# Rebalancing SBUF slots and the layer-0 MLP phase: conditioning sums, position tables, hidden-activation chains and second-matmul batching

A Trainium2 kernel in Tile, reviewed for correctness before it was run.

## The reference

~~~python
import jax
import jax.numpy as jnp
from jax import lax
import numpy as np
D_MODEL = 1024
BATCH = 1
SEQ = 512
DEPTH = 2
GRID_W = 64
CTX_LEN = 256
N_RET_HEADS = 4
RET_HEAD_DIM = 128
N_GLA_HEADS = 4
GLA_KEY_DIM = 64
GLA_VAL_DIM = 128
GLA_GATE_RANK = 16
GLA_GATE_NORM = 16.0
D_FF = 4 * D_MODEL
CHUNK = 64
ROPE_BASE = 10000.0
LN2 = 0.6931471805599453
EPS = 1e-6
RET_W = N_RET_HEADS * RET_HEAD_DIM
GLA_K = N_GLA_HEADS * GLA_KEY_DIM
GLA_V = N_GLA_HEADS * GLA_VAL_DIM
MIX_W = RET_W + GLA_V
IN_SPLITS = (RET_W, RET_W, RET_W, RET_W, GLA_K, GLA_K, GLA_V, GLA_V, GLA_GATE_RANK, GLA_GATE_RANK)
IN_W = 4 * RET_W + 2 * GLA_K + 2 * GLA_V + 2 * GLA_GATE_RANK
kernel_name = 'hybrid_retention_gla_dit_block'
def rmsnorm(x, g):
    xf = x.astype(jnp.float32)
    y = xf * lax.rsqrt(jnp.mean(xf * xf, axis=-1, keepdims=True) + EPS)
    return (y * g.astype(jnp.float32)).astype(x.dtype)
def head_layernorm(o):
    of = o.astype(jnp.float32)
    mu = jnp.mean(of, axis=-1, keepdims=True)
    var = jnp.mean(jnp.square(of - mu), axis=-1, keepdims=True)
    return ((of - mu) * lax.rsqrt(var + EPS)).astype(o.dtype)
def modulate(h, shift, scale):
    return h * (1.0 + scale) + shift
def to_heads(t, n_heads):
    b, l, _ = t.shape
    return t.reshape(b, l, n_heads, -1).transpose(0, 2, 1, 3)
def from_heads(t):
    b, h, l, d = t.shape
    return t.transpose(0, 2, 1, 3).reshape(b, l, h * d)
def grid_positions(n_rows):
    row = jnp.repeat(jnp.arange(n_rows), GRID_W).astype(jnp.float32)
    col = jnp.tile(jnp.arange(GRID_W), n_rows).astype(jnp.float32)
    return row, col
def rotary_2d(t, row_pos, col_pos):
    d = t.shape[-1]
    half = d // 2
    nf = half // 2
    inv = ROPE_BASE ** (-jnp.arange(nf, dtype=jnp.float32) / nf)
    def rot(u, p):
        ang = p[:, None] * inv[None, :]
        cos, sin = jnp.cos(ang), jnp.sin(ang)
        u1, u2 = u[..., :nf], u[..., nf:]
        return jnp.concatenate([u1 * cos - u2 * sin, u1 * sin + u2 * cos], axis=-1)
    tf = t.astype(jnp.float32)
    out = jnp.concatenate([rot(tf[..., :half], row_pos), rot(tf[..., half:], col_pos)], axis=-1)
    return out.astype(t.dtype)
def chunked_gated_linear_attention(q, k, v, log_a, s0, strict):
    b_, h_, l_, _ = q.shape
    dv = v.shape[-1]
    n_chunks = l_ // CHUNK
    f32 = jnp.float32
    def blocks(t):
        return t.astype(f32).reshape(b_, h_, n_chunks, CHUNK, t.shape[-1]).transpose(2, 0, 1, 3, 4)
    qs, ks, vs, gs = blocks(q), blocks(k), blocks(v), blocks(log_a)
    mask = jnp.tril(jnp.ones((CHUNK, CHUNK), dtype=bool), -1 if strict else 0)
    def step(s, blk):
        qc, kc, vc, gc = blk
        cum = jnp.cumsum(gc, axis=-2)
        cum_last = cum[..., -1:, :]
        q_dec = qc * jnp.exp(cum)
        k_inv = kc * jnp.exp(-cum)
        k_end = kc * jnp.exp(cum_last - cum)
        scores = jnp.where(mask, jnp.einsum('bhtd,bhsd->bhts', q_dec, k_inv), 0.0)
        o = jnp.einsum('bhts,bhsv->bhtv', scores, vc) + jnp.einsum('bhtd,bhdv->bhtv', q_dec, s)
        s_new = jnp.exp(cum_last[..., 0, :])[..., :, None] * s + jnp.einsum('bhsd,bhsv->bhdv', k_end, vc)
        return s_new, o
    s_fin, o = lax.scan(step, s0.astype(f32), (qs, ks, vs, gs))
    o = o.transpose(1, 2, 0, 3, 4).reshape(b_, h_, l_, dv)
    return o.astype(v.dtype), s_fin
def bidirectional_scan(lat_in, ctx_in):
    q, k, v, a_f, a_b = lat_in
    cq, ck, cv, ca_f, ca_b = ctx_in
    b_, h_, _, dk = q.shape
    dv = v.shape[-1]
    zero = jnp.zeros((b_, h_, dk, dv), jnp.float32)
    def flip(t):
        return jnp.flip(t, axis=2)
    c_f, s_f = chunked_gated_linear_attention(cq, ck, cv, ca_f, zero, False)
    x_f, _ = chunked_gated_linear_attention(q, k, v, a_f, s_f, False)
    c_b, s_b = chunked_gated_linear_attention(flip(cq), flip(ck), flip(cv), flip(ca_b), zero, True)
    x_b, _ = chunked_gated_linear_attention(flip(q), flip(k), flip(v), flip(a_b), s_b, True)
    return x_f + flip(x_b), c_f + flip(c_b)
def project_in(h, w_in):
    offsets = np.cumsum(np.array(IN_SPLITS))[:-1].tolist()
    return jnp.split(h @ w_in, offsets, axis=-1)
def gla_log_gate(d, up, ub):
    return jax.nn.log_sigmoid((d @ up + ub).astype(jnp.float32)) / GLA_GATE_NORM
def hybrid_mixer(h, hc, w_in, ret_decay, gate_up, gate_b, gla_norm_g, row_pos, col_pos, need_ctx):
    lat = project_in(h, w_in)
    cx = project_in(hc, w_in)
    log_gamma = jnp.log1p(-jnp.exp(ret_decay.astype(jnp.float32)))
    def retention_inputs(parts, rotate):
        q = to_heads(parts[0], N_RET_HEADS) * (RET_HEAD_DIM ** -0.5)
        k = to_heads(parts[1], N_RET_HEADS)
        if rotate:
            q = rotary_2d(q, row_pos, col_pos)
            k = rotary_2d(k, row_pos, col_pos)
        v = to_heads(parts[2], N_RET_HEADS)
        shape = q.shape[:3] + (1,)
        a_f = jnp.broadcast_to(log_gamma[0][None, :, None, None], shape)
        a_b = jnp.broadcast_to(log_gamma[1][None, :, None, None], shape)
        return q, k, v, a_f, a_b
    def gla_inputs(parts):
        q = to_heads(parts[4], N_GLA_HEADS) * (GLA_KEY_DIM ** -0.5)
        k = to_heads(parts[5], N_GLA_HEADS)
        v = to_heads(parts[6], N_GLA_HEADS)
        a_f = to_heads(gla_log_gate(parts[8], gate_up[0], gate_b[0]), N_GLA_HEADS)
        a_b = to_heads(gla_log_gate(parts[9], gate_up[1], gate_b[1]), N_GLA_HEADS)
        return q, k, v, a_f, a_b
    r_lat, r_ctx = bidirectional_scan(retention_inputs(lat, True), retention_inputs(cx, False))
    g_lat, g_ctx = bidirectional_scan(gla_inputs(lat), gla_inputs(cx))
    def merge(r, g, parts):
        ret = from_heads(head_layernorm(r)) * jax.nn.silu(parts[3])
        gla = from_heads(rmsnorm(g, gla_norm_g)) * jax.nn.silu(parts[7])
        return jnp.concatenate([ret, gla], axis=-1)
    y_lat = merge(r_lat, g_lat, lat)
    y_ctx = merge(r_ctx, g_ctx, cx) if need_ctx else None
    return y_lat, y_ctx
def squared_relu_mlp(h, w1, w2):
    return jnp.square(jax.nn.relu(h @ w1)) @ w2
def setup_inputs(seed: int = 0) -> dict:
    key = jax.random.key(seed)
    ks = jax.random.split(key, 17)
    f32 = jnp.float32
    def nrm(k, shape, s):
        return jax.random.normal(k, shape, f32) * s
    heads = jnp.arange(N_RET_HEADS, dtype=f32)
    base = jnp.stack([-(5.0 + heads) * LN2, -(5.5 + heads) * LN2], axis=0)
    ret_decay = base[None] + nrm(ks[8], (DEPTH, 2, N_RET_HEADS), 0.01)
    return {
        'x': nrm(ks[0], (BATCH, SEQ, D_MODEL), 1.0),
        'c': nrm(ks[1], (BATCH, D_MODEL), 1.0),
        'ctx': nrm(ks[2], (BATCH, CTX_LEN, D_MODEL), 1.0),
        'c_ctx': nrm(ks[3], (D_MODEL,), 1.0),
        'ada_w': nrm(ks[4], (DEPTH, D_MODEL, 6 * D_MODEL), 0.5 * D_MODEL ** -0.5),
        'ada_b': nrm(ks[5], (DEPTH, 6 * D_MODEL), 0.02),
        'norm1_g': 1.0 + nrm(ks[6], (DEPTH, D_MODEL), 0.02),
        'w_in': nrm(ks[7], (DEPTH, D_MODEL, IN_W), D_MODEL ** -0.5),
        'ret_decay': ret_decay,
        'gla_gate_up': nrm(ks[9], (DEPTH, 2, GLA_GATE_RANK, GLA_K), GLA_GATE_RANK ** -0.5),
        'gla_gate_b': nrm(ks[10], (DEPTH, 2, GLA_K), 0.1),
        'gla_norm_g': 1.0 + nrm(ks[11], (DEPTH, GLA_VAL_DIM), 0.02),
        'w_out': nrm(ks[12], (DEPTH, MIX_W, D_MODEL), MIX_W ** -0.5),
        'norm2_g': 1.0 + nrm(ks[13], (DEPTH, D_MODEL), 0.02),
        'w_mlp1': nrm(ks[14], (DEPTH, D_MODEL, D_FF), D_MODEL ** -0.5),
        'w_mlp2': nrm(ks[15], (DEPTH, D_FF, D_MODEL), D_FF ** -0.5),
        'final_g': 1.0 + nrm(ks[16], (D_MODEL,), 0.02),
    }
def reference(x, c, ctx, c_ctx, ada_w, ada_b, norm1_g, w_in, ret_decay, gla_gate_up, gla_gate_b,
              gla_norm_g, w_out, norm2_g, w_mlp1, w_mlp2, final_g):
    n_rows = x.shape[1] // GRID_W
    row_pos, col_pos = grid_positions(n_rows)
    silu_c = jax.nn.silu(c)
    silu_cc = jax.nn.silu(c_ctx)
    for layer in range(DEPTH):
        need_ctx = layer < DEPTH - 1
        mod_x = silu_c @ ada_w[layer] + ada_b[layer]
        mod_c = silu_cc @ ada_w[layer] + ada_b[layer]
        sh1, sc1, g1, sh2, sc2, g2 = [m[:, None, :] for m in jnp.split(mod_x, 6, axis=-1)]
        csh1, csc1, cg1, csh2, csc2, cg2 = jnp.split(mod_c, 6, axis=-1)
        hx = modulate(rmsnorm(x, norm1_g[layer]), sh1, sc1)
        hc = modulate(rmsnorm(ctx, norm1_g[layer]), csh1, csc1)
        mx, mc = hybrid_mixer(hx, hc, w_in[layer], ret_decay[layer], gla_gate_up[layer], gla_gate_b[layer],
                              gla_norm_g[layer], row_pos, col_pos, need_ctx)
        x = x + g1 * (mx @ w_out[layer])
        hx = modulate(rmsnorm(x, norm2_g[layer]), sh2, sc2)
        x = x + g2 * squared_relu_mlp(hx, w_mlp1[layer], w_mlp2[layer])
        if need_ctx:
            ctx = ctx + cg1 * (mc @ w_out[layer])
            hc = modulate(rmsnorm(ctx, norm2_g[layer]), csh2, csc2)
            ctx = ctx + cg2 * squared_relu_mlp(hc, w_mlp1[layer], w_mlp2[layer])
    return rmsnorm(x, final_g)
_drawn_inputs = setup_inputs
def setup_inputs(seed=0):
    import zlib
    import numpy as np
    out = dict(_drawn_inputs(seed))
    spreads = {}
    factors = {'norm1_g': 5.214,
     'gla_gate_b': 6.107,
     'gla_norm_g': 8.0,
     'norm2_g': 4.362,
     'final_g': 2.843}
    for name, (base, spread) in spreads.items():
        noise = np.random.default_rng([zlib.crc32(name.encode()), seed]).standard_normal(out[name].shape)
        drawn = base * np.exp(spread * noise) if base else spread * noise
        out[name] = jnp.asarray(drawn.astype(out[name].dtype))
    for name, factor in factors.items():
        out[name] = (out[name] * factor).astype(out[name].dtype)
    return out
~~~

## The kernel before

This version passed the check below.

Parts that the change does not touch are left out, as marked.

~~~python
from contextlib import ExitStack
import numpy as np
import concourse.bass as bass
import concourse.tile as tile
from concourse import mybir
from concourse._compat import with_exitstack
F32 = mybir.dt.float32
F32R = mybir.dt.float32r
U8 = mybir.dt.uint8
AF = mybir.ActivationFunctionType
ALU = mybir.AluOpType
AX = mybir.AxisListType
P = 128
D = 1024
KK = D // P
LAT, CTX = 512, 256
T = LAT + CTX
NCH = T // P
DEPTH = 2
NH = 4
FF = 4096
EPS = 1e-6
GATE_NORM = 16.0
RET_SCALE = 128 ** -0.5
GLA_SCALE = 64 ** -0.5
UTS = (4, 4)
WCOL = 1024
NSLOT = 47
NSPL = 5
NRAW = 4
AHEAD = 4
LOADS = 6
class Item:
    def __init__(self, name, fn, slabs=(), deps=(), ahead=AHEAD):
        self.name, self.fn, self.slabs, self.deps, self.ahead = name, fn, list(slabs), list(deps), ahead
class Chains:
    WIDTH = 3
    def __init__(self):
        self.live, self.queued, self.todo = [], [], []
    def start(self, gen):
        self.live.append(Chain(gen))
        self.live[-1].step()
# ... lines 43 to 46 left out
    def tick(self):
# ... lines 48 to 50 left out
        self.queued = [c for c in self.queued if not c.done]
        if self.todo and len(self.queued) < self.WIDTH:
            self.queued.append(self.todo.pop(0))
            self.queued[-1].step()
# ... lines 55 to 60 left out
class Chain:
    def __init__(self, gen):
        self.gen, self.done = gen, False
    def step(self):
        if not self.done:
            try:
                next(self.gen)
            except StopIteration:
                self.done = True
class Act:
    def __init__(self, hi, lo):
        self.hi, self.lo, self.made = hi, lo, []
    def ready(self, chains, t0, t1):
        for a, b, c in self.made:
            if a < t1 and t0 < b:
                chains.finish(c)
SCHEDULE = """
# ... lines 78 to 104 left out
def build(ctx: ExitStack, tc, a):
# ... lines 106 to 108 left out
    const = ctx.enter_context(tc.tile_pool(name="const", bufs=1))
    wraw = ctx.enter_context(tc.tile_pool(name="wraw", bufs=NRAW))
    wspl = ctx.enter_context(tc.tile_pool(name="wspl", bufs=NSPL))
    mp = ctx.enter_context(tc.tile_pool(name="mp", bufs=NSLOT))
    wsum = ctx.enter_context(tc.tile_pool(name="wsum", bufs=1))
    tmp_pool = ctx.enter_context(tc.tile_pool(name="tmp", bufs=6))
    sp = ctx.enter_context(tc.tile_pool(name="small", bufs=2))
    dram = ctx.enter_context(tc.tile_pool(name="dram", bufs=1, space=bass.MemoryType.DRAM))
    ps = ctx.enter_context(tc.tile_pool(name="ps", bufs=7, space=bass.MemoryType.PSUM))
    psa = ctx.enter_context(tc.tile_pool(name="psa", bufs=1, space=bass.MemoryType.PSUM))
    ch = Chains()
    def bank(name):
        return ps.tile([P, 512], F32, tag="ps", name=name)
    def work(name, dt=F32):
        return mp.tile([P, T], dt, tag="m", name=name)
    def temp(name):
        return tmp_pool.tile([P, LAT], F32, tag="t", name=name)
# ... lines 126 to 133 left out
    ALLG = [(0, LAT), (LAT, T)]
    LATG = [(0, LAT)]
    CG = [(0, 4), (4, 6)]
    def load_const(name, shape, queue=nc.sync):
        t = const.tile(shape, F32, name=f"c_{name}")
# ... lines 139 to 156 left out
    spill = [dram.tile([P, LAT], F32, name=f"spill{kk}") for kk in range(KK)]
    ones_d = const.tile([P, P], F32, name="ones_d")
    nc.vector.memset(ones_d, 1.0 / D)
    epst = const.tile([P, 1], F32, name="epst")
    nc.vector.memset(epst, EPS)
    cs = const.tile([P, KK, 32], F32, name="cs")
    nc.vector.memset(cs, 0.0)
    ca = sp.tile([P, 2 * KK], F32, name="ca", bufs=1)
# ... lines 165 to 168 left out
    cb = sp.tile([P, 2 * KK], F32, name="cb", bufs=1)
# ... lines 170 to 174 left out
    class Slab:
# ... lines 176 to 179 left out
        def load(self):
            self.raw = wraw.tile([P, WCOL], F32, tag="raw", name=f"raw_{self.name}")
            nc.sync.dma_start(self.raw, self.src)
            self.held = 1
        def split(self):
            self.held = 0
            self.hi = wspl.tile([P, WCOL], F32R, tag="hi", name=f"hi_{self.name}")
            self.lo = wspl.tile([P, WCOL], F32R, tag="lo", name=f"lo_{self.name}")
            nc.scalar.copy(self.hi, self.raw)
            self.engine.tensor_sub(self.lo, self.raw, f32(self.hi))
    class Pair:
        class Part:
# ... lines 192 to 200 left out
            def split(self):
                if self.i < 3:
                    self.hi = wspl.tile([P, WCOL], F32R, tag="hi", name=f"hi{self.i}_{self.pair.name}")
                    self.lo = wspl.tile([P, WCOL], F32R, tag="lo", name=f"lo{self.i}_{self.pair.name}")
                else:
                    self.hi = wsum.tile([P, WCOL // 2], F32R, tag="hi", name=f"hi3_{self.pair.name}")
                    self.lo = wsum.tile([P, WCOL // 2], F32R, tag="lo", name=f"lo3_{self.pair.name}")
# ... lines 208 to 215 left out
        def load(self):
            self.raw = []
            for i, src in enumerate(self.srcs):
                self.raw.append(wraw.tile([P, WCOL], F32, tag="raw", name=f"raw_{self.name}_{i}"))
# ... lines 220 to 240 left out
    class RankSlab(Slab):
        def split(self):
            self.held = 0
            self.hi = wspl.tile([P, WCOL], F32R, tag="hi", name=f"hi_{self.name}")
# ... lines 245 to 247 left out
    mod = [const.tile([P, 2, 48], F32, name=f"mod{l}") for l in range(DEPTH)]
    def ada_finish(l, pt, tiles, n, fold=1):
        m = 32 * fold * len(tiles)
        row = temp(f"adarow_{l}_{tiles[0]}")
        nc.scalar.copy(row[0:m, 0:n], pt[0:m, 0:n])
        yield
        yield
        tt = bank(f"adat_{l}_{tiles[0]}")
        for j in range(n // P):
            nc.tensor.transpose(tt[:, j * P : j * P + m], row[0:m, j * P : (j + 1) * P], ident[0:m, 0:m])
        yield
        src = tt.rearrange("p (j c m) -> p j c m", j=4, c=4)
        for i in range(fold * len(tiles)):
            f = tiles[i % len(tiles)]
            dst = mod[l][:, :, f : f + n // P]
            nc.vector.tensor_tensor(
                dst, src[:, 0 : n // P, i, 0:2].rearrange("p j v -> p v j"),
                dst if i >= len(tiles) else rep(adab[:, l, f : f + n // P], 2), op=ALU.add,
            )
    def ada_step(state, l, g, kk):
        if kk == 0:
            state["pt"] = psa.tile([P, 512], F32, tag="psa", name=f"ada_{l}_{g}")
# ... lines 270 to 273 left out
        for c in range(4):
            nc.tensor.matmul(
                pt[32 * c : 32 * c + 32, :], cs[:, kk, :], w[c // 2][:, (c % 2) * 512 : (c % 2 + 1) * 512],
                start=(kk == 0), stop=(kk == KK - 1),
            )
        if kk == KK - 1:
            state["end", l, g] = ch.start(ada_finish(l, pt, [16 * g + 4 * c for c in range(4)], 512))
    def ada_load(l, g, kk):
        ws = []
        for i in range(2):
            w = wraw.tile([P, WCOL], F32, tag="raw", name=f"adaw_{l}_{g}_{kk}_{i}")
            c0 = g * 2048 + i * WCOL
            nc.sync.dma_start(w, a["ada_w"][l, kk * P : (kk + 1) * P, c0 : c0 + WCOL])
            ws.append(w)
        return ws
# ... lines 289 to 293 left out
            ada_step(ada_state, l, g, kk)
            if ada_queue:
                ada_state["w"] = ada_load(*ada_queue[0])
    def ada_drain(l, g):
        while any(q[:2] == (l, g) for q in ada_queue):
            ada_next()
        ch.finish(ada_state["end", l, g])
    onehot = const.tile([P, 2, 32], F32, name="onehot")
    nc.vector.memset(onehot, 0.0)
    for v in range(2):
        nc.vector.memset(onehot[:, v, v : v + 1], 1.0)
    def ada_sums(l):
        acc = [work(f"adaacc_{l}_{i}") for i in range(3)]
        todo = [(u, kk) for u in range(6 * D // T) for kk in range(KK)]
        def load(i):
            u, kk = todo[i]
            w = wraw.tile([P, WCOL], F32, tag="raw", name=f"adaw_{l}_{u}_{kk}")
            nc.sync.dma_start(w[:, 0:T], a["ada_w"][l, kk * P : (kk + 1) * P, u * T : (u + 1) * T])
            return w[:, 0:T]
        nxt = load(0)
        for i, (u, kk) in enumerate(todo):
            w = nxt
            c0, c1 = [cs[:, kk, v : v + 1] for v in range(2)]
            part = acc[1 + kk % 2]
            if kk == 0:
                nc.vector.tensor_scalar(acc[0], w, c0, None, op0=ALU.mult)
            else:
                nc.vector.scalar_tensor_tensor(acc[0], w, c0, acc[0], op0=ALU.mult, op1=ALU.add)
            if kk < 2:
                nc.scalar.mul(part, w, c1)
            else:
                nc.scalar.mul(w, w, c1)
                nc.gpsimd.dma_start(part, w, accum_op=ALU.add)
            if i + 1 < len(todo):
                nxt = load(i + 1)
            yield
            if kk == KK - 1:
                yield
                yield
                pt = psa.tile([P, 512], F32, tag="psa", name=f"ada_{l}_{u}")
                for j, v in enumerate((0, 1, 1)):
                    for c in range(3):
                        nc.tensor.matmul(
                            pt[32 * c : 32 * c + 32, 0:256], onehot[:, v], acc[j][:, 256 * c : 256 * c + 256],
                            start=(j == 0), stop=(j == 2),
                        )
                ada_state["end", l] = ch.start(ada_finish(l, pt, [6 * u + 2 * c for c in range(3)], 256))
                yield
    QF = 256
    quarter_w = {}
    def quarter_load(q):
        for i in range(KK // 2):
            if q == 0:
                w = wspl.tile([P, 2, 2, QF], F32, tag="lo", name=f"adaw0_{q}_{i}")
                ws = [w[:, 0], w[:, 1]]
            else:
                ws = [
                    work(f"adaw0_{q}_{i}_{k}")[:, 0 : 2 * QF].rearrange("p (s f) -> p s f", s=2) for k in range(2)
                ]
            for k in range(2):
                kk = 2 * i + k
                src = a["ada_w"][0, kk * P : (kk + 1) * P, 0:2048].rearrange("p (s q f) -> p s q f", s=2, f=QF)
                nc.sync.dma_start(ws[k], src[:, :, q])
                quarter_w[q, kk] = ws[k]
    def quarter(q, middle=None, end=None):
        pt = psa.tile([P, 512], F32, tag="psa", name=f"ada0_{q}")
        for k2 in range(KK // 2):
            if k2 == 2 and middle:
                middle()
            for c in range(4):
                kk = 2 * k2 + c // 2
                nc.tensor.matmul(
                    pt[32 * c : 32 * c + 32, 0:QF], cs[:, kk, :], quarter_w[q, kk][:, c % 2],
                    start=(k2 == 0), stop=(k2 == KK // 2 - 1),
                )
# ... lines 369 to 371 left out
    sl0 = {j: (RankSlab if j == 0 else Slab)(a["w_in"][0, j], f"wi0_{j}") for j in (0, 1, 3)}
    sl0[1].engine = nc.gpsimd
    quarter_load(0)
    for j in (0, 1, 3):
# ... lines 376 to 380 left out
    def run(plan):
        order, last = [], {}
        for i, it in enumerate(plan):
            for s in it.slabs:
                if s not in last:
                    order.append(s)
                last[s] = i
        loaded = ready = 0
        rings = [], []
        def load_next(must):
            nonlocal loaded
            if loaded == len(order):
                return False
            limit = NRAW - (2 if ada_queue else 1) - order[loaded].raws
            if order[loaded].raws and sum(x.held for x in order[:loaded]) > limit:
                assert not must
                return False
            order[loaded].load()
            loaded += 1
            return True
        def advance(i, upto):
            nonlocal ready
# ... lines 403 to 428 left out
    def split(src, hi, lo):
        nc.scalar.copy(hi, src)
        nc.vector.tensor_sub(lo, src, f32(hi))
    def mm3(out, wh, wl, xh, xl, first, last):
        nc.tensor.matmul(out, wh, xh, start=first, stop=False)
        nc.tensor.matmul(out, wh, xl, start=False, stop=False)
        nc.tensor.matmul(out, wl, xh, start=False, stop=last)
    def project(pt, slab, c0, acts, t0, t1, ks=None, first=0, last=None):
        ks = range(len(acts)) if ks is None else ks
        last = len(acts) - 1 if last is None else last
# ... lines 439 to 449 left out
    class Norm:
# ... lines 451 to 480 left out
        def scales(self, l, which, gvec, k0=0, k1=KK):
            if k0 == 0:
                self.s = sp.tile([P, 2, KK], F32, tag="mods", name=f"mods_{self.name}", bufs=2)
            for v in range(2):
# ... lines 485 to 487 left out
                )
        def apply(self, kk, l, shift, v, t0, t1, pool=False):
            hh, hl = self.out[kk].hi[:, t0:t1], self.out[kk].lo[:, t0:t1]
            if self.keep is None:
# ... lines 492 to 505 left out
            else:
# ... lines 507 to 512 left out
                if self.keep is None:
                    nc.vector.scalar_tensor_tensor(hl, xn, bias, f32(hh), op0=ALU.add, op1=ALU.subtract)
                else:
                    nc.vector.tensor_sub(hl, xn, f32(hh))
        def apply_all(self, l, shift, v, t0, t1, ks=range(KK)):
            for kk in ks:
                if self.out[kk] is None:
                    self.out[kk] = Act(
                        work(f"hh_{self.name}_{kk}", F32R), work(f"hl_{self.name}_{kk}", F32R)
                    )
            for kk in ks:
                c = ch.queue(self.apply(kk, l, shift, v, t0, t1, kk % 3 == 2))
                self.out[kk].made.append((t0, t1, c))
    def residual(kk, pt, l, gate, v, t0, t1):
        nc.vector.scalar_tensor_tensor(
            xs[kk][:, t0:t1], pt[:, 0 : t1 - t0], mod[l][:, v, gate + kk : gate + kk + 1], xs[kk][:, t0:t1],
            op0=ALU.mult, op1=ALU.add,
        )
    norm0 = Norm("n1_0")
    def squares(t0, t1):
        for kk in range(KK):
            norm0.add_square(kk, t0, t1, kk == 0)
            if kk:
                ch.tick()
    def quarter_norm(q, groups):
        for t0, t1 in groups:
            norm0.apply_all(0, 0, int(t0 > 0), t0, t1, (2 * q, 2 * q + 1))
    def quarter_end(q, chain):
        ch.finish(chain)
        norm0.scales(0, 8, n1g, 2 * q, 2 * q + 2)
    START = (0, 1, 3)
    acc0, quarter_chain = {}, {}
    def start_project(q, groups):
        for j in START:
            for t0, t1 in groups:
                if q == 0:
                    acc0[j, t0] = bank(f"ps0_{j}_{t0}")
# ... lines 550 to 568 left out
        quarter_step(2)
        quarter_finish(2)
    def quarter_step(q):
        quarter_chain[q] = quarter(q)
        start_project(q - 1, ALLG)
    def quarter_finish(q):
        quarter_end(q, quarter_chain[q])
        quarter_norm(q, ALLG)
        for _ in range(6):
            ch.tick()
    late = {}
    def load_late():
        for name, shape in (("delta", [P, P]), ("ramp", [P, 2, P])):
            late[name] = load_const(name, shape)
    nrd = DEPTH * 2 * NH
    seg = const.tile([P, T], U8, name="seg")
    maskb = const.tile([P, NCH, P], U8, name="maskb")
    lgam = const.tile([P, nrd], F32, name="lgam")
    lgneg = const.tile([P, nrd], F32, name="lgneg")
    g128 = const.tile([P, nrd], F32, name="g128")
    kdec = const.tile([P, nrd], F32, name="kdec")
    def setup():
        nc.vector.memset(seg, 1.0)
        nc.vector.memset(chunks(seg)[:, :, 0:1], 0.0)
        for c in range(NCH):
            nc.vector.tensor_scalar(maskb[:, c], late["delta"], 0.0, None, op0=ALU.is_lt)
        re = sp.tile([P, nrd], F32, name="re", bufs=1)
        nc.scalar.activation(re, rdec, AF.Exp)
        ru = sp.tile([P, nrd], F32, name="ru", bufs=1)
        nc.vector.tensor_scalar(ru, re, -1.0, 1.0, op0=ALU.mult, op1=ALU.add)
        rl = sp.tile([P, nrd], F32, name="rl", bufs=1)
        nc.scalar.activation(rl, ru, AF.Ln)
        rd = sp.tile([P, nrd], F32, name="rd", bufs=1)
        nc.vector.tensor_scalar(rd, ru, -1.0, 1.0, op0=ALU.mult, op1=ALU.add)
        rz = sp.tile([P, nrd], F32, name="rz", bufs=1)
        nc.vector.tensor_scalar(rz, rd, 0.0, None, op0=ALU.is_equal)
# ... lines 605 to 609 left out
        nc.vector.tensor_sub(lgam, rl, rz)
        nc.vector.tensor_scalar(lgneg, lgam, -1.0, None, op0=ALU.mult)
        nc.scalar.activation(g128, lgam, AF.Exp, scale=float(P))
        kd4 = kdec.rearrange("p (l d h) -> p l d h", l=DEPTH, d=2)
        lg4 = lgam.rearrange("p (l d h) -> p l d h", l=DEPTH, d=2)
        for d in range(2):
            nc.vector.tensor_scalar(kd4[:, :, d], lg4[:, :, d], pcol[:, d : d + 1], None, op0=ALU.mult)
        nc.scalar.activation(kdec, kdec, AF.Exp)
    def layer(l, norm):
        both = l < DEPTH - 1
        GQ = ALLG if both else LATG
        CQ = CG if both else CG[:1]
        NT = T if both else LAT
        nq = NCH if both else 4
        act = norm.out
        w_in = a["w_in"][l]
        pre = f"L{l}."
        tabs = {}
        def start():
            raw = temp(f"upraw_{l}")
            nc.sync.dma_start(raw, a["upw"][l])
            upw = tabs["upw"] = work(f"upw_{l}", F32R)[:, 0 : NH * P].rearrange("p (h m) -> p h m", h=NH)
            raw = raw.rearrange("p (h m) -> p h m", h=NH)
            nc.scalar.copy(upw, raw)
            nc.vector.tensor_sub(upw[96:128], raw[96:128], f32(upw[96:128]))
            pairs = [work(f"rtab_{l}_{i}").rearrange("p (h w t) -> p h w t", h=2, w=3) for i in range(2)]
            tabs["ret"] = [pairs[h // 2][:, h % 2] for h in range(NH)]
            for name in ("cosT", "sinT"):
                late[name] = work(f"{name}_{l}")[:, 0:LAT]
                nc.sync.dma_start(late[name], a[name])
        def tables(h):
            gf, gb = l * 2 * NH + h, l * 2 * NH + NH + h
            rtab = tabs["ret"][h]
            d_, tmp = rtab[:, 0], temp(f"rtmp_{l}_{h}")[:, 0:P]
            nc.scalar.activation(d_, late["delta"], AF.Exp, scale=lgam[:, gf : gf + 1])
            nc.scalar.activation(tmp, late["delta"], AF.Exp, scale=lgneg[:, gb : gb + 1])
            nc.vector.copy_predicated(d_, maskb[:, 0], tmp)
            nc.scalar.activation(rtab[:, 1], late["ramp"][:, 0], AF.Exp, scale=lgam[:, gf : gf + 1])
            nc.scalar.activation(rtab[:, 2], late["ramp"][:, 1], AF.Exp, scale=lgam[:, gb : gb + 1])
            nc.vector.tensor_scalar(rtab[:, 1:3], rtab[:, 1:3], RET_SCALE, None, op0=ALU.mult)
        sl = [(Slab if j else RankSlab)(w_in[j], f"wi{l}_{j}") for j in range(29)]
        for j in (range(5, 9), (5, 6))[l]:
            sl[j].engine = nc.gpsimd
        def feat(j, name, groups, evac):
            def fn():
                for t0, t1 in groups:
                    pt = bank(f"ps_{name}_{t0}")
                    project(pt, sl[j], 0, act, t0, t1)
# ... lines 658 to 664 left out
        def d_evac(p_, t0, t1):
            if t0 == 0:
                tabs["d"] = work(f"dT_{l}", F32R)
            d = tabs["d"]
            nc.scalar.copy(d[:, t0:t1], p_)
            nc.vector.tensor_sub(d[64:96, t0:t1], p_[64:96], f32(d[64:96, t0:t1]))
        gq, gk = [None] * NH, [None] * NH
        def dup_evac(lst, hp2, nm, sc):
            def ev(p_, t0, t1):
                for i in range(2):
                    h = 2 * hp2 + i
                    if t0 == 0:
                        lst[h] = work(f"{nm}_{l}_{h}")
                    for d in range(2):
                        dst, src = lst[h][64 * d : 64 * d + 64, t0:t1], p_[64 * i : 64 * i + 64]
                        if d and l == 0 and hp2 == 0:
                            nc.vector.tensor_scalar(dst, src, sc, None, op0=ALU.mult)
                        else:
                            nc.scalar.mul(dst, src, sc)
            return ev
        def gq_evac(hp2):
# ... lines 686 to 691 left out
        def tok_blocks(nm, j0, vt, center):
            def mk(c2):
                def fn():
                    if c2 == 0:
                        vt[:] = [chunks(work(f"{nm}_{l}_{h}")) for h in range(NH)]
                    for c in (2 * c2, 2 * c2 + 1):
                        pt = bank(f"ps_{nm}{l}_{c}")
# ... lines 699 to 709 left out
                        if center:
                            sm = sp.tile([P, NH], F32, tag="vsum", name=f"vsum_{l}_{c}")
# ... lines 712 to 738 left out
        def gla(h):
# ... lines 740 to 753 left out
            def gB():
# ... lines 755 to 759 left out
                gs = sp.tile([P, 3, NCH], F32, tag="gst", name=f"gst_{nm}", bufs=3)
# ... lines 761 to 766 left out
            def gC():
                est = st["est"] = sp.tile([P, 3, NCH], F32, tag="gest", name=f"gest_{nm}", bufs=4)
                nc.scalar.activation(est, st["gs"], AF.Exp, scale=1.0 / GATE_NORM)
                io = st["io"] = sp.tile([P, 2, NCH], F32, tag="gio", name=f"gio_{nm}", bufs=4)
# ... lines 771 to 855 left out
        def rot_blocks(hp2):
            for nm, j in (("q", 13 + 4 * hp2), ("k", 15 + 4 * hp2)):
                groups = GQ if nm == "q" else ALLG
                def ev(part, nm=nm):
                    def fn(p_, t0, t1):
                        dst = rot.get((nm, hp2))
# ... lines 862 to 1052 left out
        TG = [(0, 0, LAT), (1, LAT, T)] if both else [(0, 0, 256), (0, 256, 512)]
# ... lines 1054 to 1056 left out
        held = {}
        def wo_part(j, ks, g, slab):
            v, t0, t1 = TG[g]
            def fn():
# ... lines 1061 to 1068 left out
        def reload():
            for kk in range(KK):
                xs[kk] = work(f"x{l}_{kk}")
                nc.gpsimd.dma_start(xs[kk][:, 0:NT], spill[kk] if l else a["xT"][kk])
        def n2_stat(g):
            def fn():
                if g == 0:
# ... lines 1076 to 1079 left out
                    if l == 0:
                        norm2.keep = {}
                norm2.stat(TG[g][1], TG[g][2])
                norm2.apply_all(l, 24, *TG[g])
                if g:
                    ch.flush()
# ... lines 1086 to 1089 left out
        NE = 4
# ... lines 1091 to 1094 left out
        for j in range(NE, KK):
            plan.append(Item(f"wo{j}", wo_part(j, korder, 0, wo[j]), [wo[j]]))
        for i, j in enumerate(second):
            s = wo[j] if j >= KK - NSPL else wo2[j]
            plan.append(Item(f"wo{j}b", wo_part(j, korder, 1, s), [s]))
            if i == 0:
                plan.append(Item("n2stat0", n2_stat(0)))
        UT = UTS[l]
        NU = FF // P // UT
        m1 = [Slab(a["w_mlp1"][l, j], f"m1_{l}_{j}") for j in range(FF // P)]
        if l:
            for j in (1, 3):
                m1[j].engine = nc.gpsimd
        slabs2 = [Slab(a["w_mlp2"][l, i], f"m2_{l}_{i}") for i in range(FF // P)]
        m2 = [slabs2[UT * u : UT * u + UT] for u in range(NU)]
        hid = {}
        nxt = Norm(f"n1_{l + 1}")
        def m1_chain(a_, pt, name, t0, t1):
            r = temp(f"relu_{name}")[:, 0 : t1 - t0]
            nc.scalar.activation(r, pt[:, 0 : t1 - t0], AF.Relu)
            nc.scalar.activation(a_.hi[:, t0:t1], r, AF.Square)
            nc.gpsimd.tensor_mul(r, r, r)
            yield
            nc.vector.tensor_sub(a_.lo[:, t0:t1], r, f32(a_.hi[:, t0:t1]))
        def hidden(u, m):
            if (u, m) not in hid:
                j = u * UT + m
                hid[u, m] = Act(work(f"hidh_{l}_{j}", F32R), work(f"hidl_{l}_{j}", F32R))
            return hid[u, m]
        def m1_part(u, m, groups):
            j = u * UT + m
            def fn():
                h = hidden(u, m)
                for t0, t1 in groups:
                    pt = bank(f"pm1_{l}_{j}_{t0}")
                    project(pt, m1[j], 0, norm2.out, t0, t1)
                    c = ch.start(m1_chain(h, pt, f"{l}_{j}_{t0}", t0, t1))
                    h.made.append((t0, t1, c))
            return fn
        def m2_part(u, jps, groups, last, batch=4):
            def fn():
                hs = [hid[u, m] for m in range(UT)]
                todo = []
                for jp, j0, j1 in jps:
                    for jj in range(j0, j1):
                        for v, t0, t1 in groups:
                            todo.append((jp * (WCOL // P // UT) + jj, m2[u][jp], jj * UT * P, v, t0, t1))
                for i in range(0, len(todo), batch):
                    pts = [bank(f"pm2_{l}_{u}_{j}_{t0}") for j, s, c0, v, t0, t1 in todo[i : i + batch]]
                    for ks in (range(0, UT - 1), range(UT - 1, UT)):
                        for pt, (j, s, c0, v, t0, t1) in zip(pts, todo[i : i + batch]):
                            project(pt, s, c0, hs, t0, t1, ks)
                    for pt, (j, s, c0, v, t0, t1) in zip(pts, todo[i : i + batch]):
                        residual(j, pt, l, 40, v, t0, t1)
                        if last and not both and t0 and j >= KK - 2:
                            nxt.late_square(j, t0, t1)
                        elif last:
                            nxt.add_square(j, t0, t1, j == 0)
                            if both and t0 == 0:
                                nc.gpsimd.dma_start(spill[j], xs[j][:, 0:LAT])
            return fn
        H = NT // 2
        KH = KK // 2
        right = {}
        def right_front(k):
            t, u = norm2.keep[k], norm2.keep[k + KH]
            nc.vector.tensor_sub(t[:, 0:H], t[:, H:NT], t[:, 0:H])
            nc.vector.tensor_sub(t[:, H:NT], u[:, H:NT], t[:, H:NT])
            yield
            nc.vector.tensor_sub(u[:, H:NT], u[:, H:NT], t[:, 0:H])
            nc.vector.tensor_sub(u[:, 0:H], u[:, 0:H], u[:, H:NT])
        def right_back(k):
            t, u = norm2.keep.pop(k), norm2.keep.pop(k + KH)
            if k % 2 == 0:
                right["t3 of", k // 2] = work(f"t3h_{l}_{k}", F32R), work(f"t3l_{l}_{k}", F32R)
            t3 = [x[:, k % 2 * H : k % 2 * H + H] for x in right["t3 of", k // 2]]
            t42 = [work(f"t4{nm}_{l}_{k}", F32R)[:, 0:NT] for nm in "hl"]
            b1, b2 = norm2.out[k], norm2.out[k + KH]
            split(u, *t42)
            yield
            split(t[:, H:NT], *t3)
            yield
            split(t[:, 0:H], b1.hi[:, H:NT], b1.lo[:, H:NT])
            for nm, x in (("t1", [b1.hi[:, H:NT], b1.lo[:, H:NT]]), ("t3", t3), ("t4", [y[:, 0:H] for y in t42]),
                          ("t2", [y[:, H:NT] for y in t42]), ("b11", [b1.hi[:, 0:H], b1.lo[:, 0:H]]),
                          ("b21", [b2.hi[:, 0:H], b2.lo[:, 0:H]]), ("b22", [b2.hi[:, H:NT], b2.lo[:, H:NT]])):
                right[nm, k] = x
        def product(pair, nm, x, pt, first=True):
            part, c0 = pair.at[nm]
            hi, lo = part.hi, part.lo
            for k in range(KH):
                w = slice(c0 + k * P, c0 + k * P + P)
                xh, xl = right[x, k]
                for i, (wt, xt) in enumerate(((hi, xh), (hi, xl), (lo, xh))):
                    nc.tensor.matmul(
                        pt[:, 0:H], wt[:, w], xt, start=first and k == 0 and i == 0, stop=k == KH - 1 and i == 2,
                        skip_group_check=True,
                    )
            ch.tick()
        def hidden_chain(c, a_, t0, relu):
            if relu:
                yield
            hh, hl = a_.hi[:, t0 : t0 + H], a_.lo[:, t0 : t0 + H]
            if relu:
                nc.scalar.activation(c, c, AF.Relu)
            nc.scalar.activation(hh, c, AF.Square)
            nc.gpsimd.tensor_mul(c, c, c)
            yield
            nc.vector.tensor_sub(hl, c, f32(hh))
        def strassen_items(j):
            pair = pairs[j]
            st, p = {}, {}
            nm = f"{l}_{j}"
            u, m0 = 2 * j // UT, 2 * j % UT
            def tail(c, m, t0, relu=True):
                h = hidden(u, m0 + m)
                h.made.append((t0, t0 + H, ch.start(hidden_chain(c, h, t0, relu))))
            def open_(i):
                p[i] = bank(f"pst{i}_{nm}")
# ... lines 1214 to 1231 left out
            def p2():
                product(pair, "a12", "b21", p[1], False)
                c = temp(f"c11_{nm}")[:, 0:H]
                nc.scalar.activation(c, p[1][:, 0:H], AF.Relu)
                tail(c, 0, 0, False)
            def p4():
                product(pair, "a22", "t4", p[3], False)
                tail(out(3, "c21", st["u2"]), 1, 0)
            def p3():
                product(pair, "s4", "b22", p[4], False)
                tail(out(4, "c12", st["u2"]), 0, H)
            for i, (fn, x) in enumerate(((p1, 0), (p6, 1), (p7, 1), (p5, 2), (p2, 0), (p4, 2), (p3, 3))):
                plan.append(Item(f"st{i}.{j}", fn, [pair.parts[x]]))
                if i % 2:
                    plan.append(Item("ada", mlp_ada))
        whole = ALLG if both else LATG
        vwhole = [(v, t0, t1) for v, (t0, t1) in enumerate(whole)]
        g0, g1 = [TG[0][1:]], [TG[1][1:]]
        def mlp_ada():
            if l + 1 < DEPTH:
                if "sums" not in ada_state:
                    ada_state["sums"] = ada_sums(l + 1)
                next(ada_state["sums"], None)
        def m1_item(u, m, groups=whole, ada=True):
            plan.append(Item(f"m1.{u}.{m}", m1_part(u, m, groups), [m1[u * UT + m]]))
            if u and ada:
                plan.append(Item("ada", mlp_ada))
        def m2_item(u, jps, groups=vwhole, last=False, ada=True, batch=4):
            jps = [(x, 0, WCOL // P // UT) if isinstance(x, int) else x for x in jps]
            plan.append(
                Item(f"m2.{u}.{jps}", m2_part(u, jps, groups, last, batch), [m2[u][x[0]] for x in jps])
            )
            if not last and ada:
                plan.append(Item("ada", mlp_ada))
        if l == 0:
            pairs = {j: Pair(a["w_mlp1"][l, 2 * j], a["w_mlp1"][l, 2 * j + 1], f"m1s_{l}_{j}") for j in range(2, FF // P // 2)}
            for m in range(UT):
                m1_item(0, m, g0, False)
                if m == 1:
                    plan.append(Item("n2stat1", n2_stat(1)))
            fronts, backs = [], []
            for k in range(UT):
                m1_item(0, k, g1, False)
                plan.append(Item(f"front{k}", lambda k=k: fronts.append(ch.start(right_front(k)))))
            tiles = [(jp, j, j + 1) for jp in range(UT) for j in range(2)]
            def back(k):
                ch.finish(fronts[k])
                backs.append(ch.start(right_back(k)))
            for i, q in enumerate(tiles):
                m2_item(0, [q], ada=False, batch=2)
                if i < KH:
                    plan.append(Item(f"back{i}", lambda k=i: back(k)))
            plan.append(Item("backs", lambda: [ch.finish(c) for c in backs]))
            for u in range(1, NU):
                for j in range(UT // 2 * u, UT // 2 * (u + 1)):
                    strassen_items(j)
                for q in tiles if u < NU - 1 else ():
                    m2_item(u, [q], batch=2)
            for g in range(2):
                for i, q in enumerate(tiles):
                    m2_item(NU - 1, [q], TG[g : g + 1], True)
                    if g == 1 and i == 1:
                        plan.append(Item("nx0", lambda: next_norm(nxt, l + 1, 0)))
            return plan, nxt
        for m in range(UT):
            m1_item(0, m, g0)
            if m == 1 - l:
                plan.append(Item("n2stat1", n2_stat(1)))
        for m in range(UT):
            m1_item(0, m, g1)
        for u in range(NU - 1):
            m2_item(u, [0])
            m1_item(u + 1, 0)
            m2_item(u, [1])
            m1_item(u + 1, 1)
            m2_item(u, [2])
            m2_item(u, [3])
            m1_item(u + 1, 2)
            m1_item(u + 1, 3)
        for g in range(2):
            for jps in ([0], [1], [2], [3]) if both or g else ([0, 1], [2], [3]):
                m2_item(NU - 1, jps, TG[g : g + 1], True)
                if g == 1 and jps == [0]:
                    plan.append(Item("nx0", lambda: next_norm(nxt, l + 1, 0)))
        return plan, nxt
    def next_norm(nxt, l, g):
        if l < DEPTH:
            if g == 0:
                for _ in ada_state["sums"]:
                    pass
                ch.finish(ada_state["end", l])
                nxt.scales(l, 8, n1g)
# ... lines 1324 to 1330 left out
        for kk in pooled:
            nc.scalar.mul(xs[kk][:, t0:t1], xs[kk][:, t0:t1], fing[:, kk : kk + 1])
        nxt.stat(t0, t1)
        rstd = nxt.ssum[:, t0:t1]
        def out(k0):
            o = temp(f"out_{k0}_{t0}").rearrange("p (k t) -> p k t", k=2)
            for i in range(2):
                x = xs[k0 + i][:, t0:t1]
                if k0 + i in pooled:
                    nc.gpsimd.tensor_mul(o[:, i], x, rstd)
                else:
                    nc.vector.scalar_tensor_tensor(
                        o[:, i], x, fing[:, k0 + i : k0 + i + 1], rstd, op0=ALU.mult, op1=ALU.mult
                    )
            nc.sync.dma_start(a["out"][k0 : k0 + 2, :, t0:t1].rearrange("k p t -> p k t"), o)
            yield
        order = (2, 4, 0, 6) if g else (0, 2, 4, 6)
        for c in [ch.queue(out(kk)) for kk in order]:
# ... lines 1349 to 1356 left out
def _constants():
# ... lines 1358 to 1360 left out
    col = np.tile(np.arange(64), LAT // 64).astype(np.float32)
# ... lines 1362 to 1427 left out
def kernel(**inputs):
# ... lines 1429 to 1432 left out
    a = {
        k: nc.dram_tensor(f"in_{k}", v.shape, mybir.dt.from_np(v.dtype), kind="ExternalInput").ap()
        for k, v in arrays.items()
    }
    a["out"] = nc.dram_tensor("out", (KK, P, LAT), F32, kind="ExternalOutput").ap()
# ... lines 1438 to 1443 left out
~~~

## The change

The change moves one buffer's worth of SBUF from the activation pool to the raw weight pool, so that two weight pairs of the Strassen-style MLP can be in flight at once. To pay for it, the next layer's conditioning sums use two vector accumulators instead of three with accumulating DMAs. The `delta` and `ramp` tables move from the constant pool into a per-layer work tile. The layer-0 second MLP matmul runs in larger batches split at the boundary between the two hidden pairs, and the squaring in the hidden chains moves from GpSimd to the Scalar engine.

~~~diff
--- before.py
+++ after.py
@@ -24,11 +24,11 @@
 RET_SCALE = 128 ** -0.5
 GLA_SCALE = 64 ** -0.5
 UTS = (4, 4)
 WCOL = 1024
-NSLOT = 47
+NSLOT = 46
 NSPL = 5
-NRAW = 4
+NRAW = 5
 AHEAD = 4
 LOADS = 6
 class Item:
     def __init__(self, name, fn, slabs=(), deps=(), ahead=AHEAD):
@@ -302,9 +302,9 @@
     nc.vector.memset(onehot, 0.0)
     for v in range(2):
         nc.vector.memset(onehot[:, v, v : v + 1], 1.0)
     def ada_sums(l):
-        acc = [work(f"adaacc_{l}_{i}") for i in range(3)]
+        acc = [work(f"adaacc_{l}_{v}") for v in range(2)]
         todo = [(u, kk) for u in range(6 * D // T) for kk in range(KK)]
         def load(i):
             u, kk = todo[i]
             w = wraw.tile([P, WCOL], F32, tag="raw", name=f"adaw_{l}_{u}_{kk}")
@@ -312,31 +312,24 @@
             return w[:, 0:T]
         nxt = load(0)
         for i, (u, kk) in enumerate(todo):
             w = nxt
-            c0, c1 = [cs[:, kk, v : v + 1] for v in range(2)]
-            part = acc[1 + kk % 2]
-            if kk == 0:
-                nc.vector.tensor_scalar(acc[0], w, c0, None, op0=ALU.mult)
-            else:
-                nc.vector.scalar_tensor_tensor(acc[0], w, c0, acc[0], op0=ALU.mult, op1=ALU.add)
-            if kk < 2:
-                nc.scalar.mul(part, w, c1)
-            else:
-                nc.scalar.mul(w, w, c1)
-                nc.gpsimd.dma_start(part, w, accum_op=ALU.add)
+            for v in range(2):
+                c = cs[:, kk, v : v + 1]
+                if kk == 0:
+                    nc.vector.tensor_scalar(acc[v], w, c, None, op0=ALU.mult)
+                else:
+                    nc.vector.scalar_tensor_tensor(acc[v], w, c, acc[v], op0=ALU.mult, op1=ALU.add)
             if i + 1 < len(todo):
                 nxt = load(i + 1)
             yield
             if kk == KK - 1:
-                yield
-                yield
                 pt = psa.tile([P, 512], F32, tag="psa", name=f"ada_{l}_{u}")
-                for j, v in enumerate((0, 1, 1)):
+                for v in range(2):
                     for c in range(3):
                         nc.tensor.matmul(
-                            pt[32 * c : 32 * c + 32, 0:256], onehot[:, v], acc[j][:, 256 * c : 256 * c + 256],
-                            start=(j == 0), stop=(j == 2),
+                            pt[32 * c : 32 * c + 32, 0:256], onehot[:, v], acc[v][:, 256 * c : 256 * c + 256],
+                            start=(v == 0), stop=(v == 1),
                         )
                 ada_state["end", l] = ch.start(ada_finish(l, pt, [6 * u + 2 * c for c in range(3)], 256))
                 yield
     QF = 256
@@ -577,10 +570,9 @@
         for _ in range(6):
             ch.tick()
     late = {}
     def load_late():
-        for name, shape in (("delta", [P, P]), ("ramp", [P, 2, P])):
-            late[name] = load_const(name, shape)
+        pass
     nrd = DEPTH * 2 * NH
     seg = const.tile([P, T], U8, name="seg")
     maskb = const.tile([P, NCH, P], U8, name="maskb")
     lgam = const.tile([P, nrd], F32, name="lgam")
@@ -633,8 +625,12 @@
             nc.scalar.copy(upw, raw)
             nc.vector.tensor_sub(upw[96:128], raw[96:128], f32(upw[96:128]))
             pairs = [work(f"rtab_{l}_{i}").rearrange("p (h w t) -> p h w t", h=2, w=3) for i in range(2)]
             tabs["ret"] = [pairs[h // 2][:, h % 2] for h in range(NH)]
+            t = work(f"pos_{l}")
+            late["delta"], late["ramp"] = t[:, 0:P], t[:, P : 3 * P].rearrange("p (d t) -> p d t", d=2)
+            for name in ("delta", "ramp"):
+                nc.sync.dma_start(late[name], a[name])
             for name in ("cosT", "sinT"):
                 late[name] = work(f"{name}_{l}")[:, 0:LAT]
                 nc.sync.dma_start(late[name], a[name])
         def tables(h):
@@ -1130,9 +1126,9 @@
                     project(pt, m1[j], 0, norm2.out, t0, t1)
                     c = ch.start(m1_chain(h, pt, f"{l}_{j}_{t0}", t0, t1))
                     h.made.append((t0, t1, c))
             return fn
-        def m2_part(u, jps, groups, last, batch=4):
+        def m2_part(u, jps, groups, last, batch=4, cut=UT - 1):
             def fn():
                 hs = [hid[u, m] for m in range(UT)]
                 todo = []
                 for jp, j0, j1 in jps:
@@ -1140,9 +1136,9 @@
                         for v, t0, t1 in groups:
                             todo.append((jp * (WCOL // P // UT) + jj, m2[u][jp], jj * UT * P, v, t0, t1))
                 for i in range(0, len(todo), batch):
                     pts = [bank(f"pm2_{l}_{u}_{j}_{t0}") for j, s, c0, v, t0, t1 in todo[i : i + batch]]
-                    for ks in (range(0, UT - 1), range(UT - 1, UT)):
+                    for ks in (range(0, cut), range(cut, UT)):
                         for pt, (j, s, c0, v, t0, t1) in zip(pts, todo[i : i + batch]):
                             project(pt, s, c0, hs, t0, t1, ks)
                     for pt, (j, s, c0, v, t0, t1) in zip(pts, todo[i : i + batch]):
                         residual(j, pt, l, 40, v, t0, t1)
@@ -1197,9 +1193,9 @@
             hh, hl = a_.hi[:, t0 : t0 + H], a_.lo[:, t0 : t0 + H]
             if relu:
                 nc.scalar.activation(c, c, AF.Relu)
             nc.scalar.activation(hh, c, AF.Square)
-            nc.gpsimd.tensor_mul(c, c, c)
+            nc.scalar.activation(c, c, AF.Square)
             yield
             nc.vector.tensor_sub(hl, c, f32(hh))
         def strassen_items(j):
             pair = pairs[j]
@@ -1255,12 +1251,12 @@
         def m1_item(u, m, groups=whole, ada=True):
             plan.append(Item(f"m1.{u}.{m}", m1_part(u, m, groups), [m1[u * UT + m]]))
             if u and ada:
                 plan.append(Item("ada", mlp_ada))
-        def m2_item(u, jps, groups=vwhole, last=False, ada=True, batch=4):
+        def m2_item(u, jps, groups=vwhole, last=False, ada=True, batch=4, cut=UT - 1):
             jps = [(x, 0, WCOL // P // UT) if isinstance(x, int) else x for x in jps]
             plan.append(
-                Item(f"m2.{u}.{jps}", m2_part(u, jps, groups, last, batch), [m2[u][x[0]] for x in jps])
+                Item(f"m2.{u}.{jps}", m2_part(u, jps, groups, last, batch, cut), [m2[u][x[0]] for x in jps])
             )
             if not last and ada:
                 plan.append(Item("ada", mlp_ada))
         if l == 0:
@@ -1284,14 +1280,17 @@
             plan.append(Item("backs", lambda: [ch.finish(c) for c in backs]))
             for u in range(1, NU):
                 for j in range(UT // 2 * u, UT // 2 * (u + 1)):
                     strassen_items(j)
-                for q in tiles if u < NU - 1 else ():
-                    m2_item(u, [q], batch=2)
+                if u < NU - 1:
+                    m2_item(u, [0], cut=2)
+                    plan.append(Item("ada", mlp_ada))
+                    for q in tiles[2:]:
+                        m2_item(u, [q], batch=2)
             for g in range(2):
-                for i, q in enumerate(tiles):
-                    m2_item(NU - 1, [q], TG[g : g + 1], True)
-                    if g == 1 and i == 1:
+                for i in range(UT):
+                    m2_item(NU - 1, [i], TG[g : g + 1], True, cut=2)
+                    if g == 1 and i == 0:
                         plan.append(Item("nx0", lambda: next_norm(nxt, l + 1, 0)))
             return plan, nxt
         for m in range(UT):
             m1_item(0, m, g0)
~~~

## The check

The check is the build for the chip, then a run in the instruction-level simulator with its race detector on. The run must end, and the outputs must be finite and agree with the reference within bounds. The ways it can end:

A. it passes
B. a data race: two accesses to the same memory (SBUF, PSUM or DRAM) that nothing orders, a PSUM bank conflict among them
C. a semaphore race: a wait that different increments can meet, or an increment or clear that is not ordered with a wait and can change what the wait sees
D. deadlock or hang: instructions wait on each other for ever, whether the build finds the cycle, the simulator stops, or the run times out
E. NaN or inf turns up in an output or on the way
F. wrong values: finite, but they differ from the reference by more than the check allows
G. a read of memory that was never written or still holds another tile's data, or an access out of bounds
H. the build refuses the kernel: no space, an operand or instruction that the hardware rules do not allow, or a check of the builder such as low-precision accumulation
I. the chip stops the program with an error

## The review, before the run

**SBUF space.** A work slot is 768·4 = 3072 B and a raw slot is 1024·4 = 4096 B, so `NSLOT = 46` with `NRAW = 5` adds 1024 B per partition. Dropping `delta` (512 B) and `ramp` (1024 B) from `const` returns 1536 B. The total falls by 512 B, so it fits if the old version did.

**Work slots in the layer-0 MLP.** During the Strassen items these are live:
- `norm2.out`: 16
- `t3`: 4
- `t4`: 8
- `xs`: 8
- one `u` of `hid`: 8
- `adaacc`: now 2

The sum is 46, exactly the new pool; with three accumulators it was 47, exactly the old one. `hid` of the next `u` waits only for `m2` of the previous `u`, which needs banks and weights but no work slot. While `right_back` runs, 16 + 8 (`keep`) + 8 (`hid`) + 8 (`xs`) = 40, and the peak at `back(2)` is 46. `ada_sums` has not started then, because those items pass `ada=False`. The layer-1 MLP needs about 16 + 8 + 16 = 40.

**Work slots in the mixer.** This is the place that deserves the least trust. The pool is one slot smaller, and `t = work(f"pos_{l}")` holds another from `start()` until the last `tables(h)`. Much of the mixer is not shown, so the peak cannot be counted. Blocked first writes let ready work on other engines pass. The old figure of 47 is explained by the MLP alone, so mixer slack is plausible but not proven.

**Position tables.** `delta` fills columns 0:128 and `ramp` 128:384, in shapes `[P, P]` and `[P, 2, P]`; the DMAs are disjoint and only those columns are read. Each layer reloads its own tile before `tables`. `setup()` reads `late["delta"]`, so it must now run after layer 0's `start()`. The call site is hidden; a wrong order would be a Python error at build.

**`ada_sums`.** Each `acc[v]` is overwritten at `kk == 0` and then accumulated on VectorE. The in-place `scalar_tensor_tensor` form was already used for `acc[0]`. The matmuls use `start=(v == 0), stop=(v == 1)` on three different 32-partition quadrants of the `psa` bank. By the Trainium skill's PSUM page, a first matmul clears bits only in its bank and quadrants, so the three groups stay independent. Row `v` receives the sum for vector `v`, as before. The removed yields only covered the accumulating DMAs; Tile orders the matmul after the vector writes, and the next `u` after the matmul.

**Step count.** 64 + 8 = 72 generator steps are needed. The plan holds 14·3 + 6·8 = 90 `mlp_ada` items, and `next_norm` drains any rest.

**Raw ring.** A Pair needs two raws, giving limit 5 − 1 − 2 = 2. Two held plus two new plus one conditioning tile is 5. `load(i + 1)` follows every read of the old `w`, so it cannot block itself.

**Second matmul.** `m2_item(u, [0], cut=2)` opens 2 columns × 2 groups = 4 banks out of 7, plus one possible `tt` from `ada_finish`. `range(0, cut)` and `range(cut, UT)` cover k = 0..3 once, with start at 0 and stop at 3. In the last `u`, `i == 0` finishes the same two output tiles as the old `i == 1`, so `nx0` keeps its place. Four slabs stay resident over both groups, within `NSPL = 5`.

**Hidden chain.** `hh` is written from `c` before `c` is squared in place on the same engine. Tile orders that write-after-read and the later subtract. `hh` and `c` both come from Square, so the low part stays the rounding remainder. An in-place activation on `c` already existed for Relu.

**Numerics.** The conditioning sum only changes its addition order in fp32.

Chances: A 0.74, B 0.02, C 0.01, D 0.12, E 0.01, F 0.03, G 0.02, H 0.05, I 0.00.

Forecast: A

## The result

The version passed the check. It also gave the right result on a Trainium2 chip.

## Which parts matter

Each of these was run through the same check:

- the change without its part at lines 306 to 326 (from `acc = [work(f"adaacc_{l}_{i}") for i in range(3)]`) of the kernel before: deadlocked ("DeadlockException: Deadlock detected! / Tile hidl_0_6_4820 (needed by I-4823, InstTensorTensor from kernel.py::1204) is waiting for a slot of tag 'm' of pool 'mp' (bufs=46); all of that tag's slots are held by adaacc_1_0_4596, adaacc_1_1_4597, adaacc_1_2_4598, hidh_0_4_4659, hidh_0_5_4635, hidh_0_6_4819, hidh_0_7_4794, hidl_0_4_4660, hidl_0_5_4636, hidl_0_7_4795, t3h_0_0_4299, t3h_0_2_4381, t3l_0_0_4300, t3l_0_2_4382, t4h_0_0_4301, t4h_0_1_4337, t4h_0_2_4383, t4h_0_3_4419, t4l_0_0_4302, t4l_0_1_4338, t4l_0_2_4384, t4l_0_3_4420, x0_0_3350, x0_1_3352, x0_2")
- the change without its part at lines 331 to 582 (from `yield`) of the kernel before: was refused by the build ("IndexError: list index out of range /   line 1358, in build: run(plan) /   line 420, in run: it.fn()")

## Why

**The result.** The whole version was built, simulated and checked, and it also gave the right numbers on a Trainium2 chip. Of two runs with a part put back, the first shows what its tightest place depends on.

**Work slots in the layer-0 MLP.** The pool has `NSLOT = 46`. During a Strassen pass the live tiles are 16 of `norm2.out`, 4 `t3`, 8 `t4`, 8 `xs`, 8 `hid` of the current `u`, and the conditioning accumulators. The new line `acc = [work(f"adaacc_{l}_{v}") for v in range(2)]` makes the total exactly 46.

The run that kept three accumulators needed 47 and deadlocked. The tool names `hidl_0_6_4820` as the waiter. Its first write is `nc.vector.tensor_sub(hl, c, f32(hh))` in `hidden_chain`. The holders it names are three `adaacc`, seven `hid`, four `t3`, eight `t4`, and `x0` tiles where the message is cut off. With 8 `xs`, that leaves 16 of the 46 slots, which matches `norm2.out`.

All these holders were written earlier in the code than the waiter, and every one has a later use:
- The `t3`, `t4` and `norm2.out` tiles are read by the Strassen items of later `u`.
- The `xs` tiles are updated by later residuals.
- The `adaacc` tiles are used until the last conditioning unit.
- The `hid` tiles 4 to 7 belong to `u = 1` and are read by `m2_part` of `u = 1`, which also reads `hidl_0_6`.

So the holders' last uses come after the waiter in the code, and the deadlock shows that none of them could run before it. With two accumulators the eighth `hid` tile gets the last slot.

**The conditioning sums.** Both accumulators are written only on VectorE, from the second step of each unit on by `nc.vector.scalar_tensor_tensor(acc[v], w, c, acc[v], op0=ALU.mult, op1=ALU.add)`. Tile orders the matmuls after these writes. The matmul loop had to change with the list. The run that put back lines 331 to 582 stopped with `IndexError: list index out of range`. It restored `for j, v in enumerate((0, 1, 1))`, whose third trip reads `acc[2]` from a list of two. The printed trace stops at `it.fn()`, so that place comes from the code.

`start=(v == 0), stop=(v == 1)` opens three groups in one bank, at partitions 0, 32 and 64. By the Trainium skill's "PSUM — Partial Sum Buffer", groups in different quadrants of one bank are independent, so no start erases another group's sum.

**Position tables.** `delta` and `ramp` take columns 0:128 and 128:384 of `pos_{l}`. Each layer loads its own tile in `start()`. Keeping only layer 0's tile would have held a slot through the MLP, which has none to spare (not run).

**Second matmul.** `range(0, cut)` and `range(cut, UT)` with `cut=2` cover the four k steps once. A batch holds at most 4 of the 7 `ps` banks.

**Hidden chain.** `nc.scalar.activation(hh, c, AF.Square)` reads `c` before the in-place square, on the same engine and ordered by Tile. `hl` is that square minus `hh`. Squaring `c` in place before writing `hh` would give a fourth power in `hh` (not run).

**What is not settled.** The second run ended before it could show whether the tables' old place in `const` still fits beside five raw buffers. The first would also have left the third accumulator out of the sums, but it never got that far. No run isolates the mixer's slot peak, `cut`, or the squaring on ScalarE. The full pass shows only that they work together.

## On a chip

A simulator pass leaves open whether the chip's Square activation, which now supplies both `hh` and the value `hl` is taken from, is as accurate as the simulated one; the Trainium skill's "ScalarE: Activation LUTs" gives square a 1 ULP generation budget. The chip run came out right, so any difference did no harm in that run; how the simulator models Square is not shown.

## The review in hindsight

The forecast was right. The deciding step was the slot count: "The sum is 46, exactly the new pool; with three accumulators it was 47, exactly the old one." The run with three accumulators confirmed it, with a deadlock over 46 slots at the eighth hidden tile. The same count explains why the lower `NSLOT` and the shorter accumulator list belong together.

The step count of 72 against 90, the bank count of 4 of 7 and the quadrant argument for the matmul flags also follow from the code. The largest doubt, the mixer's peak with the added `pos_{l}` tile, was marked as not countable, and D got the most weight after A; the pass closes it. No real flaw shows. The review did not say why the 47th tile would block for good: each holder's last use comes after the waiter and, as the deadlock shows, could not run before it.

## What to carry to other kernels

When a pool shrinks by one, count the tiles live at the fullest point and name the tile whose removal pays for it; here 46 against 47 was the difference between a pass and a deadlock. Then check whether any holder's last use can run without the waiter: a last use that depends on the waiter cannot free its slot, while one that merely comes later in the code may still be reordered before it, unless a fixed engine order such as `tc.manual_schedule` holds it behind. When a list of accumulators is shortened, follow every loop that indexes it: the old three-way matmul loop failed the build on a list of two.
